# A change to a kernel

A Trainium2 kernel in raw Bass. Each change is traced through the code before it is run; then its result is given, and at the end why.

## The inputs

From the reference program:

~~~python
D_MODEL = 2048
BATCH = 1
SEQ = 256
DEPTH = 2
HEAD_DIM = 128
EPS = 1e-6
DN_QK_HEADS = 8
DN_V_HEADS = 16
DN_DK = 128
DN_DV = 128
DN_CONV = 4
DN_CHUNK = 64
SW_HEADS = 8
SW_PATTERNS = ((128, 1), (512, 4), (2048, 16))
SW_GROUPS = 3
SW_BLOCK = 128
ROPE_THETA = 500000.0
ROPE_DIM = HEAD_DIM // 4
SC_WIDTH = 3072
SC_CONV = 3
A_Q = DN_QK_HEADS * DN_DK
A_K = DN_QK_HEADS * DN_DK
A_V = DN_V_HEADS * DN_DV
A_Z = A_V
B_Q = SW_GROUPS * SW_HEADS * HEAD_DIM
B_K = SW_HEADS * HEAD_DIM
B_V = SW_HEADS * HEAD_DIM
B_Z = B_V
HYB_IN = A_Q + A_K + A_V + A_Z + 2 * DN_V_HEADS + B_Q + B_K + B_V + B_Z
HYB_MIX = A_V + B_V
N_EVEN = (DEPTH + 1) // 2
N_ODD = DEPTH // 2
DEPTH_2 = 1
SSM_WIDTH = D_MODEL // 2
SSM_GROUP = 16
SSM_GROUPS = SSM_WIDTH // SSM_GROUP
SSM_STATE = 64
DT_MIN = 0.001
DT_MAX = 0.1
ATTN_HEADS = 8
ATTN_WIDTH = ATTN_HEADS * HEAD_DIM
MOBA_BLOCK = 256
MOBA_TOPK = 3
Q_BLOCK = 128
REL_BUCKETS = 32
REL_MAX_DIST = 128
D_FF = 4 * D_MODEL
N_MOD = 6
NEG_INF = -1e30
def setup_inputs(seed=0):
    out = dict(first_inputs(seed))
    for name, value in second_inputs(seed + 1).items():
        if name != "x":
            out[name + "_2"] = value
    return out
def setup_inputs(seed=0):
    import zlib
    import numpy as np
    out = dict(_drawn_inputs(seed))
    spreads = {}
    factors = {'rel_bias_2': 3.609,
     'norm_mix_g_2': 8.0,
     'ssm_a_re_2': 64.0,
     'ssm_a_im_2': 64.0,
     'ssm_log_dt_2': 64.0,
     'ssm_b_re_2': 64.0,
     'ssm_b_im_2': 64.0,
     'ssm_c_re_2': 64.0,
     'ssm_c_im_2': 64.0,
     'w_glu_2': 2.712,
     'b_glu_2': 61.92,
     'norm_mlp_g_2': 6.132,
     'norm_final_g_2': 7.811}
    for name, (base, spread) in spreads.items():
        noise = np.random.default_rng([zlib.crc32(name.encode()), seed]).standard_normal(out[name].shape)
        drawn = base * np.exp(spread * noise) if base else spread * noise
        out[name] = __import__('jax').numpy.asarray(drawn.astype(out[name].dtype))
    for name, factor in factors.items():
        out[name] = (out[name] * factor).astype(out[name].dtype)
    return out
~~~

## The kernel

This version passes the check below. Parts that the changes do not touch are left out, as marked.

~~~python
import math
import numpy as np
import concourse.bass as bass
from concourse import mybir
P = 128
T = 256
D = 2048
KC = D // P
EPS = 1e-6
NEG = -1e30
F32 = mybir.dt.float32
F32R = mybir.dt.float32r
# ... lines 13 to 16 left out
V_HEADS = 16
# ... lines 18 to 50 left out
HYB_CONST_WIDTHS = [
# ... lines 52 to 63 left out
HYC, HYC_N = offsets(HYB_CONST_WIDTHS)
# ... lines 65 to 69 left out
def program(nc, stack, ins, out_d):
    base0 = 16512
    top = [base0]
# ... lines 73 to 86 left out
    xs = place("xs", [P, KC, 2 * T], F32R)
# ... lines 88 to 99 left out
    arena = top[0]
    hid2 = nc.alloc_sbuf_tensor_at("hid2", [P, 32, 2 * T], F32R, offset=hid_at)
    arena2 = hid_at + 32 * 2 * T * 4
    x_at = 229344 - KC * T * 4
    x_at -= x_at % 32
    x = nc.alloc_sbuf_tensor_at("x", [P, KC, T], F32, offset=x_at)
    xacc = nc.alloc_sbuf_tensor_at("xacc", [P, KC, T], F32, offset=xs_at)
    def V(name, a=0, n=None):
        at, w = VEC[name]
        n = w - a if n is None else n
        if isinstance(a, int):
            return vec[:, at + a:at + a + n]
        return vec[:, bass.ds(at + a, n)]
    def C(name):
# ... lines 114 to 120 stand in the diff
    top[0] = arena
    hyc = place("hyc", [P, HYC_N])
    def H(name):
        at, w = HYC[name]
        return hyc[:, at:at + w]
    cb = place("cb", [P, 4, 4 + T])
    qkv = place("qkv", [P, 4, T])
    th = place("th", [P, 4, T])
    sqq = th
    zz = place("zz", [P, 2, T])
    zs = place("zs", [P, 2, T])
    gA = place("gA", [P, 4, P])
    gB = place("gB", [P, 4, P])
    eg = place("eg", [P, 2, P])
# ... lines 135 to 140 stand in the diff
    Xm = place("Xm", [P, 4, 64])
    vn0 = place("vn0", [P, 2, P])
    wTn = place("wTn", [P, 2, P])
# ... lines 144 to 147 left out
    gcum = place("gcum", [P, V_HEADS, 2])
    gnat = place("gnat", [P, V_HEADS, 2])
    ngcum = place("ngcum", [P, V_HEADS, 2])
    beta = place("beta", [P, V_HEADS, 2])
    bhalf = place("bhalf", [P, V_HEADS, 2])
    bexp = place("bexp", [P, V_HEADS, 2])
    kdecf = place("kdecf", [P, V_HEADS, 2])
    gt = place("gt", [P, 6, 2 * V_HEADS])
# ... lines 156 to 161 left out
    bzs = place("bzs", [P, T])
    bth = place("bth", [P, T])
    yb = place("yb", [P, T])
# ... lines 165 to 173 stand in the diff
    top[0] = arena
    cc = place("cc", [P, 4, T])
    uu = place("uu", [P, 4, T])
# ... lines 177 to 179 left out
    sc_end = top[0]
    top[0] = x_at - 4 * (4 * SLAB + 512)
    ada_at = top[0]
    araw = place("araw", [P, ADA_RING, SLAB])
    aacc = place("aacc", [P, 512])
    assert sc_end <= ada_at and top[0] <= x_at
    top[0] = arena2
    norm_g = place("norm_g", [P, KC])
# ... lines 188 to 196 left out
    top[0] = second
# ... lines 198 to 208 left out
    top[0] = hid_at
# ... lines 210 to 216 left out
    top[0] = hid_at + 24 * 2 * T * 4
# ... lines 218 to 230 left out
    top[0] = second
# ... lines 232 to 234 left out
    top[0] = hid_at + 24 * 2 * T * 4
# ... lines 236 to 244 left out
    top[0] = second
# ... lines 246 to 250 left out
    def sem(name):
        return stack.enter_context(nc.semaphore(name))
    G = [stack.enter_context(nc.psum_tensor(f"gemm{n}", [P, 512], F32)) for n in range(4)]
    ps0, ps1, ps2, ps3 = [stack.enter_context(nc.psum_tensor(f"side{n}", [P, 512], F32)) for n in range(4)]
    stash = nc.dram_tensor("stash", (8, P, 4 * T), F32).ap()
# ... lines 256 to 263 left out
    loads = {n: sem("in_" + n) for n in ("first", "second", "xback", "toep", "bias", "stash", "att", "gate")}
    x_ready = sem("x_ready")
    norm_sq, norm_sum, norm_var, norm_rn, norm_bc = (sem("norm_" + n) for n in ("sq", "sum", "var", "rn", "bc"))
    norm_y, norm_hi, xs_ready = sem("norm_y"), sem("norm_hi"), sem("xs_ready")
# ... lines 268 to 270 left out
    def S(name):
        if name not in Z:
            Z[name] = sem(name)
        return Z[name]
    def wait_lo(eng, q, slot):
        wait(eng, lo_ready[slot], q + 1)
    def walk(q0, nslabs, split, hook=None, slot0=0, pool=POOL_REST, after=None):
# ... lines 278 to 303 left out
    G_FF = G_WO + 4
    assert Q_END * 4 == ins["stream"].shape[0] - RING
    DELTA_AT = {1 + int(s * 1.55): s for s in range(29)}
# ... lines 307 to 312 stand in the diff
    ADA_2 = {2 * m: m for m in range(8)}
    ADA_3 = {3 * (m // 2) + m % 2: m for m in range(8)}
    ADA_1 = {m: m for m in range(8)}
# ... lines 316 to 320 left out
    def shift_of(n):
        return {3: mod[:, 0:16], 4: mod[:, 48:64]}.get(n)
# ... lines 323 to 326 left out
    def _(sp):
        sp.dma_start(x[:], ins["x"]).then_inc(loads["first"], 16)
        sp.dma_start(vec[:], ins["vec"]).then_inc(loads["first"], 16)
        sp.dma_start(cst[:], ins["cst"]).then_inc(loads["first"], 16)
        sp.dma_start(hyc[:], ins["hyc"]).then_inc(loads["first"], 16)
        sp.dma_start(wab_at[:], ins["wab"]).then_inc(loads["first"], 16)
# ... lines 333 to 336 left out
        for slot in range(RING):
# ... lines 338 to 345 left out
        def quads(q0, n, g, at, first=0):
# ... lines 347 to 369 left out
        for slot in range(RING):
# ... lines 371 to 375 left out
    def _(pe):
        mm = nc.tensor.matmul
        def group(g, q0, nslabs, rhs, ready, hook=None, slot0=0):
            for sl in range(nslabs):
                q, slot = q0 + sl // RING, sl % RING
                wait(pe, hi_ready, 4 * q + slot + 1)
                wait_lo(pe, q, slot)
                ready(sl)
                for n in range(SLAB_N):
                    if sl == 0:
                        wait(pe, bank_freed, 4 * g + n - 3)
                    for k in range(SLAB_K):
                        xk = rhs(sl * SLAB_K + k)
                        at = (k * SLAB_N + n) * P
                        first = sl == 0 and k == 0
                        last = sl == nslabs - 1 and k == SLAB_K - 1
                        mm(G[n][:, :], wh[:, slot, at:at + P], xk, start=first, stop=False,
                           skip_group_check=True)
                        op = mm(G[n][:, T:2 * T], wl[:, slot, at:at + P], xk[:, 0:T], start=False, stop=last,
                                skip_group_check=True)
                    if n == SLAB_N - 1:
                        op.then_inc(slab_used, 1)
                    elif sl == nslabs - 1:
                        op.then_inc(bank_ready, 1)
                    if hook is not None and n % 2 == 1:
                        hook(slot0 + 2 * sl + n // 2)
        def xs_of(k):
            return xs[:, k, :]
        def xs_wait(m):
            def ready(sl):
                if sl % 2 == 0:
                    wait(pe, xs_ready, 4 * m + sl // 2 + 1)
            return ready
        def norm(n):
            for q in range(4):
                wait(pe, norm_sq, 4 * n + q + 1)
                b = norm_bufs[n][0]
                for j in range(4):
                    for c in range(2):
                        op = mm(ps0[:, c:c + 1], b[:, j, c * P:(c + 1) * P], ones[:, 0:1],
                                start=(q == 0 and j == 0 and c == 0), stop=(q == 3 and j == 3),
                                skip_group_check=True)
                op.then_inc(norm_sum, 1)
            wait(pe, norm_rn, n + 1)
# ... lines 420 to 442 stand in the diff
                for a in range(2):
                    for c in range(2):
                        op = mm(ps0[:, 2 * a + c:2 * a + c + 1], sqq[:, a, c * P:(c + 1) * P], ones[:, 0:1],
                                start=True, stop=True)
                op.then_inc(S("p_norm"), 1)
            elif s == 1:
                pe.wait_ge(S("l_rn"), it + 1)
                for j in range(4):
                    mm(ps0[:, j * P:(j + 1) * P], rn[:, j:j + 1].to_broadcast([P, P]), ident, start=True, stop=True)
                for j in range(4):
                    op = mm(ps1[:, j * P:(j + 1) * P], gsel[:, j:j + 1].to_broadcast([P, P]), upper,
# ... lines 454 to 537 left out
        def attn(k, it):
# ... lines 539 to 567 left out
            elif k == 7:
                pe.wait_ge(S("b_pt"), it + 1)
                mm(ps3[:, 0:T], vnat[:, 0:P], PT[:, 0:T], start=True, stop=False, skip_group_check=True)
                mm(ps3[:, P:T], vnat[:, P:T], PT[:, T:T + P], start=False, stop=True,
                   skip_group_check=True).then_inc(S("bp_o"), 1)
        def heads(it):
            def hook(slot):
                if slot in DELTA_AT:
                    delta(DELTA_AT[slot], it)
                if slot in ATTN_AT:
                    attn(ATTN_AT[slot], it)
            return hook
# ... lines 580 to 588 stand in the diff
        def hid_of(chunks):
            return lambda k: hid[:, chunks[k], :]
        def outa_ready(sl):
            wait(pe, S("ya_lo"), 6)
            wait(pe, S("yb_lo"), 4)
        for gi in range(3):
            group(G_OUTA + gi, Q_OUTA + 2 * gi, 8, hid_of(outa_chunks), outa_ready, heads(7), 16 * gi)
        group(G_OUTA + 3, Q_OUTA + 6, 8, hid_of(outa_chunks), outa_ready)
# ... lines 597 to 599 left out
        with pe.Fori(0, 4) as i:
            group(G_OUTB + i, Q_OUTB + i, 4, hid_of(outb_chunks), outb_ready)
# ... lines 602 to 607 left out
        with pe.Fori(0, N_SC_ITER) as j:
            for gi in range(4):
                group(G_SC + 4 * j + gi, Q_SC + 8 * j + 2 * gi, 8, xs_of, xs_wait(1))
# ... lines 611 to 620 left out
        with pe.Fori(0, 2) as i:
            group(G_U + i, Q_U + 2 * i, 8, xs_of, xs_wait(2))
        def ssm(j):
            def hook(slot):
                if slot == 0:
                    pe.wait_ge(S("m_bs"), j + 1)
                    for w in range(2):
                        op = nc.tensor.transpose(ps0[:, w * P:(w + 1) * P], bs[:, w, :], ident)
                    op.then_inc(S("mp_bt"), 1)
                for g in SUM_AT.get(slot, ()):
                    pe.wait_ge(S("m_cp"), j + 1)
                    pe.wait_ge(S("m_crs"), 8 * j + g + 1)
                    for w in range(2):
                        op = mm(ps2[:, 0:T], cpad[:, w, g * P:(g + 1) * P], crs[:, g % 2, w, :],
                                start=(g == 0 and w == 0), stop=(g == 7 and w == 1), skip_group_check=True)
                    op.then_inc(S("mp_y"), 1)
                if slot in SCAN_AT:
                    g = SCAN_AT[slot]
                    pe.wait_ge(S("m_lb"), j + 1)
                    for w in range(2):
                        op = mm((ps1, ps3)[g % 2][:, w * T:(w + 1) * T], lb[:, w, g, :], uT[:, j, :], start=True, stop=True)
                    op.then_inc(S("mp_bu"), 1)
# ... lines 643 to 651 left out
        pe.wait_ge(loads["second"], 64)
        pe.wait_ge(loads["stash"], 16 * 9)
        mm(ps0[0:8, :], rel_sb[:, :], L("onehot")[0:32, :], start=True, stop=True).then_inc(S("tp_set"), 1)
        pe.wait_ge(loads["toep"], 16 * B_HEADS)
# ... lines 656 to 693 left out
        with pe.Fori(0, FF_QUARTERS) as c:
            with pe.Fori(0, 4) as i:
                group(G_FF + 8 * c + i, Q_FF + 16 * c + 2 * i, 8, xs_of, xs_wait(3))
# ... lines 697 to 703 left out
    def _(act):
        A = nc.scalar.activation
        steps = [0]
        def link(op):
            steps[0] += 1
            op.then_inc(act_step, 1)
            act.wait_ge(act_step, steps[0])
# ... lines 711 to 713 left out
        def split(q, slot, _):
# ... lines 715 to 717 left out
            A(wh[:, slot, :], raw[:, slot, :], ACT.Copy).then_inc(hi_ready, 1)
        def evac(g, q_end):
            for n in range(SLAB_N):
# ... lines 721 to 725 left out
                A(tmp[:, n, :], G[n][:, T:2 * T], ACT.Copy).then_inc(tmp_ready, 1)
        def norm(n, m=None):
            wait(act, x_ready, X_READY[n])
            sq, y = norm_bufs[n]
            for q in range(4):
                wait(act, norm_sum, 4 * n + q)
                A(sq[:, :, :], x[:, 4 * q:4 * q + 4, :], ACT.Square).then_inc(norm_sq, 1)
            if m is None:
                return
            for q in range(4):
                act.wait_ge(norm_y, 4 * m + q + 1)
                o = xs[:, 4 * q:4 * q + 4, 0:T]
                if shift_of(n) is None:
                    A(o, y[:, :, :], ACT.Copy).then_inc(norm_hi, 1)
# ... lines 740 to 742 left out
                        op = A(o[:, j, :], y[:, j, :], ACT.Identity, bias=shift_of(n)[:, k:k + 1])
                    op.then_inc(norm_hi, 1)
        for slot in range(AHEAD):
# ... lines 746 to 768 stand in the diff
                A(th[:, 2:4, :], zz[:, :, :], ACT.Tanh, scale=0.5).then_inc(S("a_z"), 1)
            elif s == 1:
                act.wait_ge(S("d_gm"), it + 1)
                A(eg[:, :, :], ps1[:, :].rearrange("p (v c i) -> p v c i", v=2, c=2)[:, :, 1, :],
                  ACT.Exp).then_inc(S("a_eg"), 1)
                for j in range(4):
                    v, c = j // 2, j % 2
                    A(gA[:, j, :], gA[:, j, :], ACT.Exp, bias=ngcum[:, 2 * it + v, c:c + 1])
                    op = A(gB[:, j, :], gB[:, j, :], ACT.Exp, scale=-1.0, bias=gcum[:, 2 * it + v, c:c + 1])
                op.then_inc(S("a_dec"), 1)
            elif s == 3:
                act.wait_ge(S("p_nat"), it + 1)
                for j in range(4):
                    v, c = j // 2, j % 2
                    A(kb[:, j, :], ps0[:, c * P:(c + 1) * P], ACT.Copy, scale=bexp[:, 2 * it + v, c:c + 1])
# ... lines 784 to 787 left out
            elif 5 <= s < 23 and (s - 5) % 3 == 2:
                lv = (s - 5) // 3 + 1
                act.wait_ge(S("p_E"), 6 * it + lv)
                A(Em[:, :, :], ps1[:, :], ACT.Copy).then_inc(S("a_E"), 1)
            elif s == 23:
                act.wait_ge(S("p_v0"), it + 1)
                A(vn0[:, :, :], ps2[:, 0:2 * P], ACT.Copy)
                A(wTn[:, :, :], ps2[:, 2 * P:4 * P], ACT.Copy, scale=-1.0).then_inc(S("a_v0"), 1)
            elif s == 26:
                act.wait_ge(S("p_o"), it + 1)
                A(osb[:, :, :], ps1[:, :], ACT.Copy)
                A(sqo[:, :, :], ps1[:, :], ACT.Square).then_inc(S("a_o"), 1)
# ... lines 800 to 803 left out
        def attn(k, it):
            if k == 0:
                act.wait_ge(bank_freed, 12 * it + 12)
                A(bth[:, :], bb[:, 5, :], ACT.Tanh, scale=0.5).then_inc(S("ba_z"), 1)
            elif k == 2:
                act.wait_ge(S("bp_vn"), it + 1)
                A(vnat[:, :], ps3[:, 0:T], ACT.Copy).then_inc(S("b_vn"), 1)
# ... lines 811 to 815 left out
            elif k == 6:
                act.wait_ge(S("bp_pt"), it + 1)
                A(PT[:, :], ps3[:, 0:384], ACT.Copy).then_inc(S("b_pt"), 1)
            elif k == 7:
                act.wait_ge(S("yb"), it + 1)
                A(hid[:, 16 + it, 0:T], yb[:, :], ACT.Copy).then_inc(S("yb_hi"), 1)
        def heads(it):
            def hook(slot):
                if slot in DELTA_AT:
                    delta(DELTA_AT[slot], it)
                if slot in ATTN_AT:
                    attn(ATTN_AT[slot], it)
            return hook
        def hyb(h, hook=None):
# ... lines 830 to 840 stand in the diff
            if gi == 3:
                act.wait_ge(S("first_done"), 1)
                act.dma_start(x[:], ins["x"]).then_inc(loads["xback"], 16)
# ... lines 844 to 847 left out
        A(cth[:, :], V("c"), ACT.Tanh, scale=0.5).then_inc(S("ca_t"), 1)
        norm(1, 1)
        with act.Fori(0, N_SC_ITER) as j:
# ... lines 851 to 854 left out
            A(sth[:, :, :], cc[:, :, :], ACT.Tanh, scale=0.5).then_inc(S("sca_t"), 1)
            act.wait_ge(S("sc_y"), j + 1)
            A(hid[:, bass.ds(4 * j, 4), 0:T], yv[:, :, :], ACT.Copy).then_inc(S("sc_hi"), 1)
        A(trg[:, 0, :], V("log_dt"), ACT.Exp).then_inc(S("s_act"), 1)
        act.wait_ge(S("s_dve"), 1)
        A(trg[:, 2, :], trg[:, 2, :], ACT.Exp).then_inc(S("s_act"), 1)
# ... lines 861 to 868 left out
        act.dma_start(ltc[:], ins["ltc"]).then_inc(loads["second"], 16)
        act.dma_start(bb1[:], ins["b1"]).then_inc(loads["second"], 16)
        act.dma_start(bb2[:], ins["b2"]).then_inc(loads["second"], 16)
        act.dma_start(sC[:], ins["c12"]).then_inc(loads["second"], 16)
        act.dma_start(rel_sb[:], ins["rel"]).then_inc(loads["stash"], 16)
# ... lines 874 to 876 left out
        def ssm(j):
            def hook(slot):
                if slot == 0:
                    A(bs[:, 0, :], bb1[:, bass.ds(j * P, P)], ACT.Copy)
                    A(bs[:, 1, :], bb2[:, bass.ds(j * P, P)], ACT.Copy).then_inc(S("m_bs"), 1)
                elif slot == 1:
                    for w in range(2):
                        op = A(cpad[:, w, :].rearrange("p (g s) -> p g s", s=144)[:, :, 0:16],
                               sC[:, w, bass.ds(8 * j, 8), :], ACT.Copy)
                    op.then_inc(S("m_cp"), 1)
            return hook
        act.wait_ge(S("s_dve"), 2)
        with act.Fori(0, SSM_CHUNKS) as j:
# ... lines 890 to 892 left out
            act.dma_start(stash[j], stage[:, :, :]).then_inc(loads["stash"], 16)
            act.wait_ge(S("m_in"), j + 1)
            A(yg[:, :], yg[:, :], ACT.Tanh, scale=math.sqrt(2 / math.pi)).then_inc(S("m_t"), 1)
            act.wait_ge(S("m_yg"), j + 1)
            A(hid2[:, 16 + j, 0:T], uT[:, j, :], ACT.Copy).then_inc(S("m_hi"), 1)
        for i in range(2):
# ... lines 899 to 905 left out
            A(hid2[:, 4 * i:4 * i + 4, 0:T], uT[:, 4 * i:4 * i + 4, :], ACT.Copy).then_inc(S("glu_hi"), 1)
        act.wait_ge(loads["stash"], 16 * 9)
# ... lines 908 to 919 left out
        with act.Fori(0, B_HEADS) as h:
# ... lines 921 to 923 left out
            A(qvs[:, 1, :], att[:, 3 * h + 2, :], ACT.Copy).then_inc(S("t_qv"), 1)
# ... lines 925 to 931 left out
            A(mPT[:, :], ps2[:, 0:384], ACT.Copy).then_inc(S("t_pt"), 1)
            act.wait_ge(S("t_y"), h + 1)
            A(hid2[:, 8 + h, 0:T], my[:, :], ACT.Copy).then_inc(S("t_hi"), 1)
        with act.Fori(0, 4) as i:
            for gi, n, q in ((0, 4, 0), (1, 8, 1), (2, 4, 3)):
                def first_gate(slot):
                    if gi == 1 and slot == 2:
                        act.dma_start(macc[:, :, :], stash[4 + i]).then_inc(loads["gate"], 16)
                walk(Q_MRG + 4 * i + q, n, split, first_gate)
                evac(G_MRG + 3 * i + gi, Q_MRG + 4 * i + q + n // 4)
                if gi == 1:
                    act.wait_ge(bank_freed, 4 * (G_MRG + 3 * i + gi) + 4)
                    A(sg[:, :, :], sg[:, :, :], ACT.Tanh, scale=0.5)
                    act.wait_ge(loads["gate"], 16 * i + 16)
                    A(macc[:, :, :], macc[:, :, :], ACT.Tanh, scale=0.5).then_inc(S("mg_t"), 1)
            act.wait_ge(S("mrg"), i + 1)
            A(hid2[:, bass.ds(16 + 4 * i, 4), 0:T], macc[:, :, :], ACT.Copy).then_inc(S("mrg_hi"), 1)
# ... lines 949 to 952 left out
        with act.Fori(0, FF_QUARTERS) as c:
            with act.Fori(0, 4) as i:
# ... lines 955 to 957 left out
                A(hid2[:, bass.ds(4 * i, 4), 0:T], mt[:, :, :], ACT.Copy).then_inc(S("ff_hi"), 1)
# ... lines 959 to 963 left out
    def _(pool):
        def split(q, slot, mine):
# ... lines 966 to 970 left out
            nc.gpsimd.tensor_tensor(wl[:, slot, :], raw[:, slot, :], wh[:, slot, :].bitcast(F32),
                                    ALU.subtract).then_inc(lo_ready[slot], 1)
# ... lines 973 to 975 left out
        def heads(it):
            def hook(slot):
                s = DELTA_AT.get(slot)
                if s == 0:
                    nc.gpsimd.tensor_copy(gsel[:, :], gcum_g(it))
                    pool.wait_ge(S("d_nrm"), it + 1)
                    nc.gpsimd.tensor_tensor(rn[:, 0:4], nrm[:, 0:4], mhalf[:, 0:4], ALU.pow
                                            ).then_inc(S("l_rn"), 1)
                elif s == 27:
                    pool.wait_ge(S("d_onrm"), it + 1)
                    nc.gpsimd.tensor_tensor(rn[:, 4:8], nrm[:, 4:8], mhalf[:, 4:8], ALU.pow
                                            ).then_inc(S("l_orn"), 1)
            return hook
        def gcum_g(it):
            return gnat[:, bass.ds(2 * it, 2), :]
        nc.gpsimd.memset(mhalf[:, :], -0.5).then_inc(S("l_half"), 1)
        pool.wait_ge(S("l_half"), 1)
# ... lines 993 to 1001 stand in the diff
        for gi in range(4):
            walk(Q_OUTA + 2 * gi, 8, split, heads(7) if gi < 3 else None, 16 * gi, POOL_HYB,
                 None if gi < 3 else POOL_REST)
# ... lines 1005 to 1015 left out
        def tables(j):
            def hook(slot):
                if slot not in TABLE_AT:
                    return
                g = TABLE_AT[slot]
                bc, bsn = (t[:, bass.ds(8 * j + g, 1), :].rearrange("p o a -> p (o a)").unsqueeze(2)
                           .to_broadcast([P, 16, 16]) for t in (cA, sA))
                sc_, ssn = (t[:, bass.ds(8 * j + g, 1), :].to_broadcast([P, 16, 16]) for t in (cB, sB))
                pc_, ps_ = prods[g % 2]
                v = [t[:, n, :].rearrange("p (a b) -> p a b", a=16) for t in (pc_, ps_) for n in range(2)]
                pool.wait_ge(S("m_tab"), 8 * j + g + 1)
                nc.gpsimd.tensor_tensor(v[0], bc, sc_, ALU.mult)
                nc.gpsimd.tensor_tensor(v[1], bsn, ssn, ALU.mult)
                nc.gpsimd.tensor_tensor(v[2], bsn, sc_, ALU.mult)
                nc.gpsimd.tensor_tensor(v[3], bc, ssn, ALU.mult).then_inc(S("m_prod"), 1)
# ... lines 1031 to 1047 left out
    def _(dve):
        tt, ts, stt = nc.vector.tensor_tensor, nc.vector.tensor_scalar, nc.vector.scalar_tensor_tensor
        steps = [0]
        def link(op):
            steps[0] += 1
            op.then_inc(dve_step, 1)
            dve.wait_ge(dve_step, steps[0])
# ... lines 1055 to 1057 left out
        def split(q, slot, pools):
# ... lines 1059 to 1063 left out
            tt(wl[:, slot, :], raw[:, slot, :], wh[:, slot, :].bitcast(F32), ALU.subtract).then_inc(lo_ready[slot], 1)
# ... lines 1065 to 1067 left out
        def added(g):
            dve.wait_ge(bank_freed, 4 * g + 4)
        def low(out, y, hi):
            return tt(out, y, hi.bitcast(F32), ALU.subtract)
        def norm(n, m, w, into=None):
            sq, y = norm_bufs[n]
            dve.wait_ge(norm_sum, 4 * n + 4)
            ts(nrm[:, 0:2], ps0[:, 0:2], 1.0 / D, EPS, ALU.mult, ALU.add).then_inc(norm_var, 1)
            dve.wait_ge(norm_bc, n + 1)
            for q in range(4):
# ... lines 1078 to 1083 left out
                wait(dve, xs_ready, 4 * m + q)
# ... lines 1085 to 1090 left out
                hi = xs[:, 4 * q:4 * q + 4, 0:T]
                lo = xs[:, 4 * q:4 * q + 4, T:2 * T]
                if shift_of(n) is None:
                    op = low(lo, y[:, :, :], hi)
                else:
                    for j in range(4):
                        k = 4 * q + j
                        op = stt(lo[:, j, :], y[:, j, :], shift_of(n)[:, k:k + 1], hi[:, j, :].bitcast(F32),
                                 ALU.add, ALU.subtract)
                op.then_inc(xs_ready, 1)
        for slot in range(AHEAD):
            split(0, slot, POOL_HYB)
# ... lines 1103 to 1139 stand in the diff
                    if tap == 0:
                        op = ts(qkv[:, n, :], src, w, None, ALU.mult)
                    else:
# ... lines 1143 to 1151 stand in the diff
                ts(nrm[:, 0:4], ps0[:, 0:4], 4 * EPS, None, ALU.add).then_inc(S("d_nrm"), 1)
                dve.wait_ge(S("a_z"), it + 1)
                stt(zs[:, :, :], th[:, 2:4, :], 1.0, zz[:, :, :], ALU.add, ALU.mult)
            elif s == 1:
                dve.wait_ge(S("p_bc"), it + 1)
                stt(qkv[:, 0, :], qkv[:, 0, :], DK_SCALE, ps0[:, 0:T], ALU.mult, ALU.mult)
                tt(qkv[:, 1, :], qkv[:, 1, :], ps0[:, T:2 * T], ALU.mult).then_inc(S("d_qk"), 1)
                pv = ps1[:, :].rearrange("p (j i) -> p j i", j=4)
                tt(gA[:, :, :], pv, four(H("mask_t")), ALU.add)
                tt(gB[:, :, :], pv, four(H("mask_s")), ALU.add).then_inc(S("d_gm"), 1)
# ... lines 1162 to 1172 left out
            elif s == 4:
                dve.wait_ge(S("p_AT"), it + 1)
                pv = ps2[:, :].rearrange("p (j i) -> p j i", j=4)
# ... lines 1176 to 1180 left out
            elif 5 <= s < 23:
# ... lines 1182 to 1188 left out
                elif part == 1:
                    dve.wait_ge(S("p_DX"), 6 * it + lv)
                    left = Dm[:, :, :].rearrange("p j (m two b) -> p j m two b", two=2, b=b)[:, :, :, 0, :]
                    pv = ps0[:, 256:512].rearrange("p (j m b) -> p j m b", j=4, b=b)
                    tt(left, pv, left, ALU.add).then_inc(S("d_D"), 1)
# ... lines 1194 to 1201 left out
            elif s == 27:
                dve.wait_ge(S("p_osum"), it + 1)
                ts(nrm[:, 4:8], ps2[:, 0:4], 1.0 / P, EPS, ALU.mult, ALU.add).then_inc(S("d_onrm"), 1)
# ... lines 1205 to 1213 left out
        def attn(k, it):
# ... lines 1215 to 1225 left out
            elif k in (3, 4, 5):
                dve.wait_ge(S("bp_s"), 3 * it + k - 2)
                m = H("att_mask").rearrange("p (a i) -> p a i", a=3)
                if k == 3:
                    sel, pv = (slice(0, 3), slice(0, P)), ps3[:, 0:384].rearrange("p (a i) -> p a i", a=3)
                elif k == 4:
                    sel, pv = (slice(0, 2), slice(P, 3 * P)), ps3[:, :].rearrange("p (a i) -> p a i", a=2)
                else:
                    sel, pv = (slice(2, 3), slice(P, 3 * P)), ps3[:, 0:T].unsqueeze(1)
                stt(Sb[:, sel[0], sel[1]], pv, DK_SCALE, m[:, sel[0], sel[1]], ALU.mult, ALU.add
                    ).then_inc(S("b_s"), 1)
                if k == 5:
# ... lines 1238 to 1248 left out
                    ts(Pb[:, P:3 * P], Pb[:, P:3 * P], smx[:, 5:6], None, ALU.mult).then_inc(S("b_p"), 1)
            elif k == 7:
                dve.wait_ge(S("bp_o"), it + 1)
                stt(yb[:, :], ps3[:, 0:T], 0.5, bzs[:, :], ALU.mult, ALU.mult).then_inc(S("yb"), 1)
# ... lines 1253 to 1255 left out
        def heads(it):
            def hook(slot):
                if slot in DELTA_AT:
                    delta(DELTA_AT[slot], it)
                if slot in ATTN_AT:
                    attn(ATTN_AT[slot], it)
            return hook
        def hyb(h, hook=None):
            for gi in range(3):
                walk(6 * h + 2 * gi, 8, split, hook, 16 * gi, POOL_HYB)
                g = 3 * h + gi
                for n in range(4):
# ... lines 1268 to 1279 stand in the diff
                 None if gi < 3 else POOL_REST)
            if gi == 3:
                dve.wait_ge(S("ya_lo"), 8)
                ts(smx[:, 0:1], smx[:, 0:1], 0.0, None, ALU.mult).then_inc(S("first_done"), 1)
            for n in range(4):
                add(G_OUTA + gi, n, xacc[:, 4 * gi + n, :])
        with dve.Fori(0, 4) as i:
# ... lines 1287 to 1290 left out
            added(G_OUTB + i)
            dve.wait_ge(loads["xback"], 16)
# ... lines 1293 to 1302 left out
        def ada(g, m):
            dve.wait_ge(ada_in[m % ADA_RING], 16 * (2 * g + m // ADA_RING + 1))
            for k in range(2):
# ... lines 1306 to 1310 left out
                else:
                    stt(aacc[:, :], src, w, aacc[:, :], ALU.mult, ALU.add).then_inc(S("ada_used"), 1)
                    dve.wait_ge(S("ada_used"), 8 * g + m + 1)
        def beside(g, at, first=0):
            def hook(slot):
                if slot % 2 == 0 and first + slot // 2 in at:
                    ada(g, at[first + slot // 2])
            return hook
        def ada_out(g):
            dve.wait_ge(S("ada_sum"), g + 1)
            tt(mod[:, bass.ds(4 * g, 4)], ps2[:, 0:4], V("b_ada", 4 * g, 4), ALU.add).then_inc(S("ada_mod"), 1)
        with dve.Fori(0, N_SC_ITER) as j:
            restart()
            for gi in range(4):
# ... lines 1325 to 1342 left out
                elif gi == 3:
                    dve.wait_ge(S("sca_t"), j + 1)
                    link(stt(cc[:, :, :], sth[:, :, :], 1.0, cc[:, :, :], ALU.add, ALU.mult))
                    stt(yv[:, :, :], yv[:, :, :], 0.5, cc[:, :, :], ALU.mult, ALU.mult).then_inc(S("sc_y"), 1)
# ... lines 1347 to 1463 left out
        def ssm(j):
            def hook(slot):
                if slot == 0:
                    dve.wait_ge(S("mp_bt"), j + 1)
                    for w in range(2):
                        op = tt(lb[:, w, :, :], ps0[:, w * P:(w + 1) * P].unsqueeze(1).to_broadcast([P, 8, P]),
                                L("emask").unsqueeze(2).to_broadcast([P, 8, P]), ALU.mult)
                    op.then_inc(S("m_lb"), 1)
                if slot in SCAN_AT:
                    g = SCAN_AT[slot]
                    pc_, ps_ = prods[g % 2]
                    dve.wait_ge(S("m_prod"), 8 * j + g + 1)
                    tt(CS[:, 0, :], pc_[:, 0, :], pc_[:, 1, :], ALU.subtract)
                    tt(CS[:, 1, :], ps_[:, 0, :], ps_[:, 1, :], ALU.add).then_inc(S("m_tab"), 1)
                    dve.wait_ge(S("m_tab"), 8 * j + g + 3)
                    dve.wait_ge(S("mp_bu"), 8 * j + g + 1)
                    link(tt(t1[:, :, :], (ps1, ps3)[g % 2][:, :].rearrange("p (w i) -> p w i", w=2), CS[:, :, :], ALU.mult))
                    link(tt(t1[:, 0, :], t1[:, 0, :], t1[:, 1, :], ALU.add))
                    link(nc.vector.tensor_tensor_scan(rr[:, :], mag[:, bass.ds(8 * j + g, 1)].to_broadcast([P, T]),
                                                      t1[:, 0, :], 0.0, ALU.mult, ALU.add))
                    tt(crs[:, g % 2, :, :], rr[:, :].unsqueeze(1).to_broadcast([P, 2, T]), CS[:, :, :], ALU.mult
                       ).then_inc(S("m_crs"), 1)
                    dve.wait_ge(S("m_crs"), 8 * j + g + 1)
# ... lines 1487 to 1603 left out
def constant_tables():
# ... lines 1605 to 1643 left out
    top = (i < 64)
# ... lines 1645 to 1662 left out
def lay_out(i):
    f = {k: np.asarray(v) for k, v in i.items()}
    hyb = f["hyb_w_in"][0]
    order = []
    conv_order = []
    for h in range(QK_HEADS):
        qkv = [h, 8 + h, 16 + 2 * h, 17 + 2 * h]
# ... lines 1670 to 1736 left out
~~~

## The check

Each version is built for the chip and then run in the instruction-level simulator with its race detector on. The run must end, and the outputs must be finite and agree with the reference within bounds. A version can fail by a data race, a semaphore race, a deadlock, NaN or inf, wrong values, a read of memory that it has not written, or a refusal by the build. The simulator fills memory that was never written with NaN and refuses most reads of bytes that still belong to an earlier tile. The race detector takes semaphore waits and drains, with what follows from them, as order. Queue order serves between TensorE's matmuls and transposes, except in the row-tile case below; on another engine it does not order a compute instruction's write after an earlier compute instruction's read, whatever the distance. It also counts as data races, when nothing orders them, two engines on one PSUM bank and 32-partition quadrant, reads included; two matmuls from different row tiles of one tiling mode into one bank and quadrant; and two Pool instructions in which different Q7 cores both read or both write the same 16 partitions, the cores being counted from each operand's start partition. A wait on an engine's compute instruction covers its earlier compute instructions. Most reads of SBUF or PSUM bytes last written under another tensor's name are refused, padding included.

## Change 1, to the kernel above

~~~diff
--- before.py
+++ after.py
@@ -114,7 +114,7 @@
         at, w = CST[name]
         return cst[:, at:at + w]
     ident, upper, ones = C("ident"), C("upper"), C("ones")
-    top[0] = arena + 32768
+    top[0] = arena + 16384
     nsq0 = place("nsq0", [P, 4, T])
     nyb0 = place("nyb0", [P, 4, T])
     assert top[0] <= x_at
@@ -135,6 +135,7 @@
     kb = place("kb", [P, 4, P])
     kd = place("kd", [P, 2, P])
     rhsv = place("rhsv", [P, 4, P])
+    wab_off = top[0]
     AT = place("AT", [P, 4, P])
     Dm = place("Dm", [P, 4, P])
     Em = place("Em", [P, 4, P])
@@ -165,9 +166,9 @@
     smx = place("smx", [P, 8])
     osb, sqo = AT, Dm
     yh = kb
-    wab_at = nc.alloc_sbuf_tensor_at("wab", [P, KC, 32], F32, offset=arena + 4 * HYC_N + 64)
-    wabh = nc.alloc_sbuf_tensor_at("wabh", [P, KC, 32], F32R, offset=arena + 4 * HYC_N + 64 + 2048)
-    wabl = nc.alloc_sbuf_tensor_at("wabl", [P, KC, 32], F32R, offset=arena + 4 * HYC_N + 64 + 4096)
+    wab_at = nc.alloc_sbuf_tensor_at("wab", [P, KC, 32], F32, offset=wab_off)
+    wabh = nc.alloc_sbuf_tensor_at("wabh", [P, KC, 32], F32R, offset=wab_off + 2048)
+    wabl = nc.alloc_sbuf_tensor_at("wabl", [P, KC, 32], F32R, offset=wab_off + 4096)
     top[0] = arena
     nsq = place("nsq", [P, 4, T])
     nyb = place("nyb", [P, 4, T])
@@ -307,6 +308,9 @@
     ATTN_AT = {3 + 4 * k: k for k in range(8)}
     outa_chunks = list(range(0, 12)) + list(range(16, 20))
     outb_chunks = list(range(12, 16)) + list(range(20, 24))
+    TAP_AT = {17: 0, 19: 1, 21: 2, 23: 3}
+    GATE_PE, GATE_ACT = {33: 0, 39: 1}, {18: 0, 35: 1, 37: 2, 41: 3}
+    GATE_DVE = {20: 0, 34: 1, 36: 2, 38: 3, 40: 4, 42: 5}
     TABLE_AT = {s: g for g, s in enumerate((0, 1, 3, 4, 6, 8, 9, 11))}
     SCAN_AT = {s: g for g, s in enumerate((2, 3, 5, 6, 8, 10, 11, 13))}
     SUM_AT = {5: (0,), 6: (1,), 8: (2,), 10: (3,), 11: (4,), 13: (5,), 15: (6, 7)}
@@ -420,23 +424,24 @@
             for c in range(2):
                 op = mm(ps1[:, c * P:(c + 1) * P], rn[:, c:c + 1].to_broadcast([P, P]), ident, start=True, stop=True)
             op.then_inc(norm_bc, 1)
-        def gates():
-            pe.wait_ge(S("gate_dve"), 1)
-            pe.wait_ge(xs_ready, 4)
-            for c in range(2):
-                for k in range(KC):
-                    lh = xs[:, k, c * P:(c + 1) * P]
-                    ll = xs[:, k, T + c * P:T + (c + 1) * P]
-                    o = ps0[:, 32 * c:32 * c + 32]
-                    mm(o, lh, wabh[:, k, :], start=(k == 0), stop=False, skip_group_check=True)
-                    mm(o, lh, wabl[:, k, :], start=False, stop=False, skip_group_check=True)
-                    op = mm(o, ll, wabh[:, k, :], start=False, stop=(k == KC - 1), skip_group_check=True)
-            op.then_inc(S("gate_pe"), 1)
-            pe.wait_ge(S("gate_dve"), 4)
-            for c in range(2):
-                mm(ps1[:, 16 * c:16 * c + 16], upper, gnat[:, :, c], start=True, stop=True)
-                op = mm(ps1[:, 32 + 16 * c:48 + 16 * c], ones, gnat[:, :, c], start=True, stop=True)
-            op.then_inc(S("gate_pe"), 1)
+        def gates(step):
+            if step == 0:
+                pe.wait_ge(S("gate_dve"), 1)
+                for c in range(2):
+                    for k in range(KC):
+                        lh = xs[:, k, c * P:(c + 1) * P]
+                        ll = xs[:, k, T + c * P:T + (c + 1) * P]
+                        o = ps0[:, 32 * c:32 * c + 32]
+                        mm(o, lh, wabh[:, k, :], start=(k == 0), stop=False, skip_group_check=True)
+                        mm(o, lh, wabl[:, k, :], start=False, stop=False, skip_group_check=True)
+                        op = mm(o, ll, wabh[:, k, :], start=False, stop=(k == KC - 1), skip_group_check=True)
+                op.then_inc(S("gate_pe"), 1)
+            elif step == 1:
+                pe.wait_ge(S("gate_dve"), 4)
+                for c in range(2):
+                    mm(ps1[:, 16 * c:16 * c + 16], upper, gnat[:, :, c], start=True, stop=True)
+                    op = mm(ps1[:, 32 + 16 * c:48 + 16 * c], ones, gnat[:, :, c], start=True, stop=True)
+                op.then_inc(S("gate_pe"), 1)
         def delta(s, it):
             if s == 0:
                 pe.wait_ge(S("d_sq"), it + 1)
@@ -580,9 +585,8 @@
         pe.wait_ge(loads["first"], 80)
         pe.wait_ge(setup, 1)
         norm(0)
-        gates()
         for gi in range(3):
-            group(gi, 2 * gi, 8, xs_of, xs_wait(0))
+            group(gi, 2 * gi, 8, xs_of, xs_wait(0), lambda slot: gates(GATE_PE.get(slot)), 16 * gi)
         with pe.Fori(1, QK_HEADS) as h:
             for gi in range(3):
                 group(3 * h + gi, 6 * h + 2 * gi, 8, xs_of, lambda sl: None, heads(h - 1), 16 * gi)
@@ -746,23 +750,28 @@
             split(0, slot, POOL_HYB)
         act.wait_ge(loads["first"], 80)
         norm(0, 0)
-        act.wait_ge(loads["first"], 80)
-        act.wait_ge(xs_ready, 4)
-        A(wabh[:, :, :], wab_at[:, :, :], ACT.Copy).then_inc(S("gate_act"), 1)
-        act.wait_ge(S("gate_dve"), 2)
-        A(gt[:, 1, :], gt[:, 0, :], ACT.Exp, scale=-1.0).then_inc(S("gate_act"), 1)
-        A(gt[:, 3, :], gt[:, 2, :], ACT.Exp, scale=-1.0).then_inc(S("gate_act"), 1)
-        A(gt[:, 5, :], V("a_log"), ACT.Exp).then_inc(S("gate_act"), 1)
-        act.wait_ge(S("gate_dve"), 3)
-        A(gt[:, 3, :], gt[:, 3, :], ACT.Ln).then_inc(S("gate_act"), 1)
-        act.wait_ge(S("gate_dve"), 5)
-        A(bexp[:, :, :], gcum[:, :, :], ACT.Exp).then_inc(S("gate_act"), 1)
-        A(kdecf[:, :, :], kdecf[:, :, :], ACT.Exp).then_inc(S("gate_act"), 1)
-        def conv_act(h):
-            act.wait_ge(S("d_conv"), h + 1)
-            A(th[:, :, :], qkv[:, :, :], ACT.Tanh, scale=0.5).then_inc(S("a_tanh"), 1)
-            act.wait_ge(S("d_silu"), h + 1)
-            A(sqq[:, 0:2, :], qkv[:, 0:2, :], ACT.Square).then_inc(S("d_sq"), 1)
+        def gates(step):
+            if step == 0:
+                A(wabh[:, :, :], wab_at[:, :, :], ACT.Copy).then_inc(S("gate_act"), 1)
+            elif step == 1:
+                act.wait_ge(S("gate_dve"), 2)
+                A(gt[:, 1, :], gt[:, 0, :], ACT.Exp, scale=-1.0).then_inc(S("gate_act"), 1)
+                A(gt[:, 3, :], gt[:, 2, :], ACT.Exp, scale=-1.0).then_inc(S("gate_act"), 1)
+                A(gt[:, 5, :], V("a_log"), ACT.Exp).then_inc(S("gate_act"), 1)
+            elif step == 2:
+                act.wait_ge(S("gate_dve"), 3)
+                A(gt[:, 3, :], gt[:, 3, :], ACT.Ln).then_inc(S("gate_act"), 1)
+            elif step == 3:
+                act.wait_ge(S("gate_dve"), 5)
+                A(bexp[:, :, :], gcum[:, :, :], ACT.Exp).then_inc(S("gate_act"), 1)
+                A(kdecf[:, :, :], kdecf[:, :, :], ACT.Exp).then_inc(S("gate_act"), 1)
+        def conv(slot, h):
+            if slot == 26:
+                act.wait_ge(S("d_conv"), h + 1)
+                A(th[:, :, :], qkv[:, :, :], ACT.Tanh, scale=0.5).then_inc(S("a_tanh"), 1)
+            elif slot == 30:
+                act.wait_ge(S("d_silu"), h + 1)
+                A(sqq[:, 0:2, :], qkv[:, 0:2, :], ACT.Square).then_inc(S("d_sq"), 1)
         def delta(s, it):
             if s == 0:
                 act.wait_ge(bank_freed, 12 * it + 8)
@@ -830,11 +839,18 @@
             for gi in range(3):
                 walk(6 * h + 2 * gi, 8, split, hook, 16 * gi, POOL_HYB)
                 evac(3 * h + gi, 6 * h + 2 * gi + 2)
-                if gi == 0:
-                    conv_act(h)
-        hyb(0)
+        def first_head(slot):
+            gates(GATE_ACT.get(slot))
+            conv(slot, 0)
+        def both(h):
+            before = heads(h - 1)
+            def hook(slot):
+                before(slot)
+                conv(slot, h)
+            return hook
+        hyb(0, first_head)
         with act.Fori(1, QK_HEADS) as h:
-            hyb(h, heads(h - 1))
+            hyb(h, both(h))
         for gi in range(4):
             walk(Q_OUTA + 2 * gi, 8, split, heads(7) if gi < 3 else None, 16 * gi, POOL_HYB,
                  None if gi < 3 else POOL_REST)
@@ -993,9 +1009,9 @@
         for slot in range(AHEAD):
             split(0, slot, POOL_HYB)
         norm(0)
-        pool.wait_ge(S("gate_pe"), 2)
         for gi in range(3):
             walk(2 * gi, 8, split, pool=POOL_HYB)
+        pool.wait_ge(S("gate_pe"), 2)
         with pool.Fori(1, QK_HEADS) as h:
             for gi in range(3):
                 walk(6 * h + 2 * gi, 8, split, heads(h - 1), 16 * gi, POOL_HYB)
@@ -1103,37 +1119,47 @@
         dve.wait_ge(loads["first"], 80)
         ts(dnh[:, 0:1], V("dn_norm"), 0.5, None, ALU.mult).then_inc(setup, 1)
         norm(0, 0, V("norm0"))
-        dve.wait_ge(S("gate_act"), 1)
-        tt(wabl[:, :, :], wab_at[:, :, :], wabh[:, :, :].bitcast(F32), ALU.subtract).then_inc(S("gate_dve"), 1)
-        dve.wait_ge(S("gate_pe"), 1)
-        pv = ps0[:, 0:64].rearrange("p (c a h) -> p c a h", c=2, a=2)
+        link(nc.vector.memset(cb[:, :, :], 0.0))
         def ch(row):
             return gt[:, row, :].rearrange("p (c h) -> p c h", c=2)
         def hc(t):
             return t[:, :, :].rearrange("p h c -> p c h")
-        link(nc.vector.tensor_copy(ch(0), pv[:, :, 0, :]))
-        link(tt(ch(4), pv[:, :, 1, :], V("dt_bias").rearrange("p (c h) -> p c h", c=2), ALU.add))
-        stt(gt[:, 2, :], gt[:, 4, :], -1.0, gt[:, 4, :], ALU.mult, ALU.max).then_inc(S("gate_dve"), 1)
-        dve.wait_ge(S("gate_act"), 4)
-        ts(gt[:, 3, :], gt[:, 3, :], 1.0, None, ALU.add).then_inc(S("gate_dve"), 1)
-        link(ts(gt[:, 1, :], gt[:, 1, :], 1.0, None, ALU.add))
-        link(nc.vector.reciprocal(gt[:, 1, :], gt[:, 1, :]))
-        link(nc.vector.tensor_copy(hc(beta), ch(1)))
-        ts(bhalf[:, :, :], beta[:, :, :], 0.5, None, ALU.mult)
-        dve.wait_ge(S("gate_act"), 5)
-        link(stt(gt[:, 4, :], gt[:, 4, :], 0.0, gt[:, 3, :], ALU.max, ALU.add))
-        stt(hc(gnat), ch(5), -1.0, ch(4), ALU.mult, ALU.mult).then_inc(S("gate_dve"), 1)
-        dve.wait_ge(S("gate_pe"), 2)
-        pg = ps1[:, 0:64].rearrange("p (a c h) -> p a c h", a=2, c=2)
-        link(nc.vector.tensor_copy(hc(gcum), pg[:, 0]))
-        ts(ngcum[:, :, :], gcum[:, :, :], -1.0, None, ALU.mult)
-        tt(hc(kdecf), pg[:, 1], hc(gcum), ALU.subtract).then_inc(S("gate_dve"), 1)
-        dve.wait_ge(S("gate_act"), 7)
-        link(tt(bexp[:, :, :], bexp[:, :, :], beta[:, :, :], ALU.mult))
-        link(nc.vector.memset(cb[:, :, :], 0.0))
-        def conv_dve(h):
-            added(3 * h)
-            for tap in range(4):
+        def gates(step):
+            if step == 0:
+                dve.wait_ge(S("gate_act"), 1)
+                tt(wabl[:, :, :], wab_at[:, :, :], wabh[:, :, :].bitcast(F32), ALU.subtract
+                   ).then_inc(S("gate_dve"), 1)
+            elif step == 1:
+                dve.wait_ge(S("gate_pe"), 1)
+                pv = ps0[:, 0:64].rearrange("p (c a h) -> p c a h", c=2, a=2)
+                link(nc.vector.tensor_copy(ch(0), pv[:, :, 0, :]))
+                link(tt(ch(4), pv[:, :, 1, :], V("dt_bias").rearrange("p (c h) -> p c h", c=2), ALU.add))
+                stt(gt[:, 2, :], gt[:, 4, :], -1.0, gt[:, 4, :], ALU.mult, ALU.max).then_inc(S("gate_dve"), 1)
+            elif step == 2:
+                dve.wait_ge(S("gate_act"), 4)
+                ts(gt[:, 3, :], gt[:, 3, :], 1.0, None, ALU.add).then_inc(S("gate_dve"), 1)
+                link(ts(gt[:, 1, :], gt[:, 1, :], 1.0, None, ALU.add))
+                link(nc.vector.reciprocal(gt[:, 1, :], gt[:, 1, :]))
+                link(nc.vector.tensor_copy(hc(beta), ch(1)))
+                link(ts(bhalf[:, :, :], beta[:, :, :], 0.5, None, ALU.mult))
+            elif step == 3:
+                dve.wait_ge(S("gate_act"), 5)
+                link(stt(gt[:, 4, :], gt[:, 4, :], 0.0, gt[:, 3, :], ALU.max, ALU.add))
+                stt(hc(gnat), ch(5), -1.0, ch(4), ALU.mult, ALU.mult).then_inc(S("gate_dve"), 1)
+            elif step == 4:
+                dve.wait_ge(S("gate_pe"), 2)
+                pg = ps1[:, 0:64].rearrange("p (a c h) -> p a c h", a=2, c=2)
+                link(nc.vector.tensor_copy(hc(gcum), pg[:, 0]))
+                link(ts(ngcum[:, :, :], gcum[:, :, :], -1.0, None, ALU.mult))
+                tt(hc(kdecf), pg[:, 1], hc(gcum), ALU.subtract).then_inc(S("gate_dve"), 1)
+            elif step == 5:
+                dve.wait_ge(S("gate_act"), 7)
+                link(tt(bexp[:, :, :], bexp[:, :, :], beta[:, :, :], ALU.mult))
+        def conv(slot, h):
+            if slot in TAP_AT:
+                tap = TAP_AT[slot]
+                if tap == 0:
+                    added(3 * h)
                 for n in range(4):
                     w = V("dn_conv", 16 * h + 4 * n + tap, 1)
                     src = cb[:, n, 1 + tap:1 + tap + T]
@@ -1143,9 +1169,11 @@
                         op = stt(qkv[:, n, :], src, w, qkv[:, n, :], ALU.mult, ALU.add)
                 if tap < 3:
                     link(op)
-            op.then_inc(S("d_conv"), 1)
-            dve.wait_ge(S("a_tanh"), h + 1)
-            stt(qkv[:, :, :], th[:, :, :], 1.0, qkv[:, :, :], ALU.add, ALU.mult).then_inc(S("d_silu"), 1)
+                else:
+                    op.then_inc(S("d_conv"), 1)
+            elif slot == 28:
+                dve.wait_ge(S("a_tanh"), h + 1)
+                stt(qkv[:, :, :], th[:, :, :], 1.0, qkv[:, :, :], ALU.add, ALU.mult).then_inc(S("d_silu"), 1)
         def delta(s, it):
             if s == 0:
                 dve.wait_ge(S("p_norm"), it + 1)
@@ -1268,12 +1296,19 @@
                     out = (cb[:, n, 4:4 + T] if gi == 0 else
                            (zz[:, n, :] if n < 2 else bb[:, n - 2, :]) if gi == 1 else bb[:, n + 2, :])
                     add(g, n, out)
-                if gi == 0:
-                    conv_dve(h)
-        hyb(0)
+        def first_head(slot):
+            gates(GATE_DVE.get(slot))
+            conv(slot, 0)
+        def both(h):
+            before = heads(h - 1)
+            def hook(slot):
+                before(slot)
+                conv(slot, h)
+            return hook
+        hyb(0, first_head)
         with dve.Fori(1, QK_HEADS) as h:
             restart()
-            hyb(h, heads(h - 1))
+            hyb(h, both(h))
         restart()
         for gi in range(4):
             walk(Q_OUTA + 2 * gi, 8, split, heads(7) if gi < 3 else None, 16 * gi, POOL_HYB,
~~~

### Trace

1. Hunks in order.
   - `nsq0`/`nyb0` move from `arena + 32768` to `arena + 16384`.
   - `wab_off` is recorded after `rhsv`, and `wab`, `wabh`, `wabl` move there.
   - Slot tables `TAP_AT`, `GATE_PE`, `GATE_ACT`, `GATE_DVE` are added.
   - PE: `gates` is split into two steps (ps0, ps1, `gate_pe`) hooked into head 0's groups. `xs_ready` wait removed.
   - ACT: `gates` has four steps, and `conv` runs at slots 26 and 30. Waits on `loads["first"]` and `xs_ready` removed.
   - Pool: the `gate_pe` wait moves after head 0's walks.
   - DVE: the `cb` memset comes first, `gates` has six steps, and conv taps run at 17, 19, 21, 23 and silu at 28. `bhalf` gains a link.

2. Do the moved weights collide with anything? Let H = 4*HYC_N bytes. From `arena`, ignoring alignment: `cb` 4160, `qkv` and `th` 8192, `zz` and `zs` 4096, `gA` and `gB` 4096, `eg` 1024, `kb` 2048, `kd` 1024, `rhsv` 2048. So `wab_off` is about H + 26688. The three weight tensors are 16*32*4 = 2048 bytes each, 6144 in all, which is exactly `AT`, `Dm`, `Em`. The norm buffers are two of 4096, at 16384..24576, below H + 26688. The DMA into `wab` and ACT's norm writes are therefore disjoint. PE reads the weights at slot 33 of head 0. `AT` is first written by head 1's delta, where DVE at s == 4 waits for `p_AT`, a PE increment after those reads.

3. Does `nsq0` overwrite `hyc`? It does only if H exceeds 16384. The widths are left out. The printed uses show an att_mask of 3*384 = 1152 words plus 128-wide masks. The old layout needed H + 64 + 6144 below 32768. No printed line shows an overlap; the exact H stays open.

4. Can the norm buffers leave a bad write order for what lies over them (`qkv`, `th`, `zz`, depending on H)? `link(nc.vector.memset(cb...))` makes DVE wait on an instruction after its last `low` read, and that wait covers earlier ones. DVE writes `zz` and `qkv` later than this. ACT writes `th` at slot 26 after `d_conv`. PE's reads of `nsq0` end before `norm_sum`, which DVE waited on; ACT's reads of `nyb0` feed `norm_hi`, whose result `low` needs as `hi`. The memset itself would hit DVE's unwaited `nyb0` reads only if `cb`, ending at H + 4160, passed 20480, that is, H above 16320: the same open quantity as step 3.

5. PE slots. The hook argument is `slot0 + 2*sl + n//2` on odd n, so gi 0, 1, 2 cover 0..15, 16..31, 32..47. Slot 33 is gi 2, sl 0, n 3; slot 39 is sl 3, n 3. Is the dropped `xs_ready` wait missed? In gi 0, sl = 6 gives `xs_wait(0)` the value 6//2 + 1 = 4, well before slot 33. Banks ps0 and ps1 are not gemm banks, and head 0 runs no delta. PE had passed `norm_rn`, so DVE's ps0 read in the norm was done. ps1 is written at slot 39 after `gate_dve` 4, after DVE's norm reads.

6. Gate counts by hand. ACT 18 makes `gate_act` 1. DVE 20 waits 1 and makes `gate_dve` 1. PE 33 waits `gate_dve` 1 and makes `gate_pe` 1. DVE 34 waits that and makes `gate_dve` 2. ACT 35 waits 2 and makes `gate_act` 4. DVE 36 waits 4 and makes `gate_dve` 3. ACT 37 waits 3 and makes `gate_act` 5. DVE 38 waits 5 and makes `gate_dve` 4. PE 39 waits 4 and makes `gate_pe` 2. DVE 40 makes `gate_dve` 5; ACT 41 makes `gate_act` 7; DVE 42 waits 7. Each wait names an earlier slot, and each semaphore has one incrementing engine.

7. Can the slab pipeline close a cycle with those waits? DVE stops at slot 34 (slab 17 of the head) for PE at slab 16, whose split is behind DVE in its walk. PE at slab 16 needs gi 1's banks freed, and the evacuation precedes the gi 2 walk. PE at slot 39 waits for DVE at slab 19, and PE's `slab_used` for slab 19 was attached to the matmul before the hook. So neither side needs a later act of the other. The body of `walk` is left out; delta hooks already use odd and even slots this way.

8. Gate data. `ch(0)` and `ch(4)` are linked before the `gate_dve` increment; `gt` row 1 is linked step by step. `gcum` and `ngcum` are linked, and `kdecf` is signalled by `gate_dve` 5 before ACT's exp. ACT's `wabh` lost its own load wait, but `act.wait_ge(loads["first"], 80)` stands before `norm(0, 0)`. The Trainium skill says the DRAIN that follows every DVE op does not make a same-engine read after write safe; the links supply the waits here.

9. Who uses the gate results first in head 1? Pool's `gsel` copy reads `gnat` after `gate_pe` 2, which followed `gate_dve` 4. ACT's `ngcum`, `gcum` and `bexp` reads follow `d_gm`, incremented by DVE after slot 42's link. PE's ps1 write at delta s = 1 follows `l_rn`, hence `d_nrm`, hence DVE's ps1 reads at slot 40. Ordered.

10. Conv in a middle trip, h = 3. `added(9)` waits `bank_freed` 40, which the gi 0 evacuation into `cb` reaches. Taps at 17, 19, 21 are linked, and tap 3 at 23 makes `d_conv` 4. ACT 26 waits 4; DVE 28 waits `a_tanh` 4; ACT 30 waits `d_silu` 4 and squares into `th`. Then h = 4 starts delta it = 3 at slot 1, with PE waiting `d_sq` 4. At h = 7 the values are 8, and it = 7 runs in the OUTA walks. No circle: 23, 26, 28, 30 rise.

11. Does the later conv overwrite head h-1's `qkv` or `th` too soon? The old conv ran after slot 15; the new first write is at slot 17, with delta s = 10 (slot 16) already issued. It is strictly later, so every earlier wait still stands before it. `th[:, 2:4]` is read by DVE at delta s = 0, and ACT's write at 26 follows `d_conv` from a later DVE instruction. `cb` is next written a head later, after DVE waited `a_tanh`, which follows all tap reads. `zz` is written after slot 31 as before, with ACT's read covered by DVE's `a_z` wait.

12. Loop bookkeeping: the taps' links stay inside the Fori body after `restart()`, which is printed at the loop head, and head 0's extra links precede the first `restart()`. Its body is left out.

13. Weighing: the riskiest new access is `nsq0` at 16384 beside the weights at H + 26688, closed below by the byte sum and open above only through H. The gate chain is closed by rising slots and single-engine counts. The forecast is a pass, with the unseen `hyc` width as the main doubt.

Verdict before the run: it passes the check (chance of passing: 83 in 100).

### Result

The version passed the check.

## Why change 1 passed

A near version read memory that it had not written, or went out of bounds:

~~~text
RuntimeError: Attempt to read data for sbuf tensor wab_109 (id: 66) accessed memory that's potentially conflicting with
  - nyb0_68 (line 79, 
~~~

From that version to this one:

~~~diff
--- before.py
+++ after.py
@@ -115,5 +115,5 @@
         return cst[:, at:at + w]
     ident, upper, ones = C("ident"), C("upper"), C("ones")
-    top[0] = arena + 32768
+    top[0] = arena + 16384
     nsq0 = place("nsq0", [P, 4, T])
     nyb0 = place("nyb0", [P, 4, T])
~~~

The place that could most easily have broken is the new home of the gate weights. `wab` is loaded at the start but read only at slots 18 and 20 of head 0, after `norm(0, 0)` has written `nsq0` and `nyb0`.

With H = 4*HYC_N, the printed tensors put `wab` at about H + 26688 to H + 28736 (alignment apart). `top[0] = arena + 16384` keeps the norm buffers at 16384 to 24576, below any such address.

The near version differs only in `top[0] = arena + 32768`. There `nyb0` covers 36864 to 40960. The message says a read of `wab` meets bytes in conflict with `nyb0`, so the two overlapped, which means H lies between about 8128 and 14272.

The waits on `loads["first"]` that ACT and DVE pass before `norm(0, 0)` put their norm writes after the load, so the weights were likely lost before `A(wabh[:, :, :], wab_at[:, :, :], ACT.Copy)` read them. The deciding rule, that most reads of bytes last written under another tensor's name are refused, is the checker's, and the message confirms it for this read of `wab`.

The same H keeps `hyc` below 16384. `cb` may overlap `nsq0`, but the DVE memset follows its wait on `norm_sum`.

On a chip. No chip run of this version is shown, and a pass in the simulator leaves that open.

The trace in hindsight. The forecast was right. Step 2 decided it: the sum 26688 and the norm range 16384 to 24576 recount correctly, as do the three 2048-byte weights over `AT`, `Dm`, `Em`. 

Step 3 left H open, and the closing part of step 4 hung on H above 16320. The near version's message settles both, since an overlap of `wab` with `nyb0` needs H below about 14272. Steps 7 and 12 rest on the left-out bodies of `walk` and `restart()`, and step 2's first write of `AT` on left-out lines; the pass agrees with them in the simulator only.

To carry over. When a load-time tensor's read is moved later and its address changed, add up its byte range against every buffer written between load and read, including scratch placed by a separate `top[0]` line.
